# A change to a kernel

A Trainium2 kernel in Tile. Each change is traced through the code before it is run; then its result is given, and at the end why.

## The inputs

From the reference program:

~~~python
D_MODEL = 1024
BATCH = 1
SEQ = 256
DEPTH = 1
DEC_BATCH = 1
DEC_SEQ = 2048
PAST_LEN = 128
EPS = 1e-6
CHUNK = 64
GLA_HEADS = 4
GLA_DK = 32
GLA_DV = 64
GLA_RANK = 16
GLA_GATE_NORM = 16.0
GLA_QK = GLA_HEADS * GLA_DK
GLA_V = GLA_HEADS * GLA_DV
GLA_COLS = 2 * GLA_QK + 2 * GLA_V + 2 * GLA_RANK
RWKV_HEADS = 4
RWKV_HD = 64
RWKV_W = RWKV_HEADS * RWKV_HD
RWKV_W_RANK = 64
RWKV_A_RANK = 64
RWKV_G_RANK = 128
RWKV_LN_EPS = 64e-5
RWKV_COLS = 3 * RWKV_W + 2 * RWKV_W_RANK + 2 * RWKV_A_RANK + RWKV_G_RANK
SSD_HEADS = 8
SSD_HD = 64
SSD_INNER = SSD_HEADS * SSD_HD
SSD_STATE = 128
SSD_GROUPS = 2
SSD_CONV = 5
SSD_CONV_CH = SSD_INNER + 2 * SSD_GROUPS * SSD_STATE
SSD_COLS = SSD_INNER + SSD_CONV_CH + 2 * SSD_HEADS
D_MIX = GLA_V + RWKV_W + SSD_INNER
D_IN = GLA_COLS + RWKV_COLS + SSD_COLS
D_FF = -(-8 * D_MODEL // (3 * 256)) * 256
kernel_name = 'hybrid_gla_rwkv7_ssd_bidir_encoder'
~~~

The reference program's inputs, by name, type and shape:

~~~text
x_prompt: float32 [1, 256, 1024]
x_sample: float32 [1, 2048, 1024]
norm_mix: float32 [1, 1024]
w_in: float32 [1, 1024, 3504]
w_out: float32 [1, 1024, 1024]
gla_a_up: float32 [1, 2, 16, 128]
gla_a_bias: float32 [1, 2, 128]
gla_norm: float32 [1, 64]
rwkv_mu: float32 [1, 1152]
rwkv_w0: float32 [1, 2, 256]
rwkv_w_up: float32 [1, 2, 64, 256]
rwkv_a0: float32 [1, 2, 256]
rwkv_a_up: float32 [1, 2, 64, 256]
rwkv_g_up: float32 [1, 128, 256]
rwkv_k_k: float32 [1, 256]
rwkv_k_a: float32 [1, 256]
rwkv_r_k: float32 [1, 256]
rwkv_ln_g: float32 [1, 256]
rwkv_ln_b: float32 [1, 256]
ssd_conv_w: float32 [1, 5, 1024]
ssd_conv_b: float32 [1, 1024]
ssd_dt_bias: float32 [1, 2, 8]
ssd_A_log: float32 [1, 2, 8]
ssd_D: float32 [1, 8]
ssd_norm: float32 [1, 512]
norm_ffn: float32 [1, 1024]
ffn_gate: float32 [1, 1024, 2816]
ffn_up: float32 [1, 1024, 2816]
ffn_down: float32 [1, 2816, 1024]
final_norm: float32 [1024]
~~~

## The kernel

This version passes the check below. Parts that the changes do not touch are left out, as marked.

~~~python
from contextlib import ExitStack
import numpy as np
import concourse.bass as bass
import concourse.tile as tile
from concourse import mybir
F32 = mybir.dt.float32
F32R = mybir.dt.float32r
BF16 = mybir.dt.bfloat16
I8 = mybir.dt.int8
I32 = mybir.dt.int32
AF = mybir.ActivationFunctionType
ALU = mybir.AluOpType
PSUM = bass.MemoryType.PSUM
DRAM = bass.MemoryType.DRAM
P = 128
D = 1024
KD = D // P
DFF = 2816
FT = DFF // P
TB = 256
GS = 512
EPS = 1e-6
EM05 = float(np.exp(-0.5))
G_Q, G_K, G_V, G_G, G_A = 0, 128, 256, 512, 768
R0 = 800
S_Z, S_X, S_DT = 1952, 2464, 3488
def constants():
# ... lines 28 to 40 left out
    i64 = np.tile(np.eye(64, dtype=np.float32), (2, 1))
# ... lines 42 to 48 left out
    for b in (1, 2, 4, 8, 16, 32):
        low = (j // (2 * b) == t // (2 * b)) & ((j // b) % 2 == 1) & ((t // b) % 2 == 0)
        for n, x in ((f"w{b}f", low.T), (f"w{b}b", low)):
            ci.append(np.tile(x, (2, 1)).astype(np.float32))
# ... lines 53 to 57 left out
CF, CF_AT, CI, CI_AT = constants()
class Encoder:
    def __init__(self, ctx, tc, ins, y_prompt, y_sample):
# ... lines 61 to 66 left out
        pool = lambda n, b, **k: ctx.enter_context(tc.tile_pool(name=n, bufs=b, **k))
# ... lines 68 to 77 left out
    def tt(self, out, a, b, op, eng=None):
        (eng or self.nc.vector).tensor_tensor(out=out, in0=a, in1=b, op=op)
    def ts(self, out, a, s1, s2=None, op0=ALU.mult, op1=ALU.add, eng=None):
        e = eng or self.nc.vector
        if s2 is None:
            e.tensor_scalar(out=out, in0=a, scalar1=s1, scalar2=None, op0=op0)
        else:
            e.tensor_scalar(out=out, in0=a, scalar1=s1, scalar2=s2, op0=op0, op1=op1)
    def stt(self, out, a, s, b, op0, op1, eng=None):
        (eng or self.nc.vector).scalar_tensor_tensor(out=out, in0=a, scalar=s, in1=b, op0=op0, op1=op1)
    def act(self, out, in_, f, **k):
        self.nc.scalar.activation(out=out, in_=in_, func=f, **k)
    def copy(self, out, in_, eng):
        if eng == "a":
            self.nc.scalar.activation(out=out, in_=in_, func=AF.Copy)
        elif eng == "p":
            self.nc.gpsimd.tensor_copy(out=out, in_=in_)
        else:
            self.nc.vector.tensor_copy(out=out, in_=in_)
    def mm(self, out, lhsT, rhs, start=True, stop=True, tp=None, lax=False):
        self.nc.tensor.matmul(out, lhsT=lhsT, rhs=rhs, start=start, stop=stop, tile_position=tp, skip_group_check=lax)
    SLOT = {"av0": "b9", "av1": "b9x", "acc0": "b4a", "acc1": "b4b", "acc2": "b4c", "acc3": "b4d", "gate": "b4e",
# ... lines 100 to 103 left out
    FREE = {"N": "b4d", "T": "b4a", "gsq": "b9", "sth": "b4b", "sxd": "b9x"}
    def scan(self, out, mask, x):
        self.nc.vector.tensor_tensor_scan(out=out.rearrange("p a b -> p (a b)"), data0=mask[:].rearrange("p a b -> p (a b)"),
                                          data1=x, initial=0.0, op0=ALU.mult, op1=ALU.add)
    def m(self, shape, tag, dt=F32, bufs=1):
        slot = self.FREE.get(tag) if self.free else None
        slot = slot or self.SLOT.get(tag)
        if slot:
            tag, bufs = slot, 1
        self.uid = getattr(self, "uid", 0) + 1
        return self.mp.tile(shape, dt, tag=tag, name=f"{tag}_{self.uid}", bufs=bufs)
    def ps(self, pool, tag):
        self.uid = getattr(self, "uid", 0) + 1
        return pool.tile([P, 512], F32, tag=tag, name=f"{tag}_{self.uid}")
    def dense(self, wide=True):
        self.turn = (self.turn + wide) % 3
        return self.ps(self.gps, "g") if wide and self.turn == 0 else self.ps(self.dps, "d")
    def bc(self, ap, axis, n):
        a = ap.unsqueeze(axis)
        s = list(a.shape)
        s[axis] = n
        return a.to_broadcast(s)
    def setup(self):
        nc, ins, cp = self.nc, self.ins, self.cp
        o, w = CF_AT["ident"]
        ident = cp.tile([P, w], F32, name="ident")
# ... lines 130 to 132 left out
        self.rn = cp.tile([P, self.NT // P], F32, name="rn")
        dr = lambda s, n: self.dr.tile(s, F32, name=n, tag=n)
# ... lines 135 to 145 left out
    def setup_mixers(self):
        nc, ins, cp = self.nc, self.ins, self.cp
        o = CF_AT["ident"][1]
        cf = cp.tile([P, CF.shape[1] - o], F32, name="cf")
        nc.scalar.dma_start(out=cf[:], in_=ins["cf"][:, o:])
        self.c.update({n: cf[:, a - o:a - o + w] for n, (a, w) in CF_AT.items() if a >= o})
        ci = cp.tile([P, CI.shape[1]], I8, name="ci")
        cw = self.hp.tile([P, D], F32, tag="x", name="x", bufs=2)
# ... lines 154 to 156 left out
        def col(name, ap, n, scale=None):
            t = cp.tile([P, n], F32, name=name)
            with nc.allow_non_contiguous_dma(reason="parameters by channel"):
                nc.scalar.dma_start(out=t[:], in_=ap)
            return t
        def row(name, ap, n):
            t = cp.tile([P, n], F32, name=name)
            nc.scalar.dma_start(out=t[:], in_=ap.partition_broadcast(P))
            return t
        chan = lambda n: ins[n][0].rearrange("(t p) -> p t", p=P)
        self.mu = col("mu", chan("rwkv_mu"), 9)
        self.omu = cp.tile([P, 9], F32, name="omu")
        self.ts(self.omu[:], self.mu[:], -1.0, 1.0)
        self.hmu = cp.tile([P, 9], F32, name="hmu")
# ... lines 171 to 173 left out
        self.hw0 = cp.tile([P, 4], F32, name="hw0")
        self.ts(self.hw0[:], w0[:], 0.5)
        self.ha0 = cp.tile([P, 4], F32, name="ha0")
# ... lines 177 to 179 left out
        self.oka = cp.tile([P, 2], F32, name="oka")
# ... lines 181 to 184 left out
        self.wup = cp.tile([P, 256], F32, name="wup")
        nc.scalar.dma_start(out=self.wup[:], in_=ins["rwkv_w_up"][0].rearrange("d r c -> (d r) c"))
        self.aup = cp.tile([P, 256], F32, name="aup")
        nc.scalar.dma_start(out=self.aup[:], in_=ins["rwkv_a_up"][0].rearrange("d r c -> (d r) c"))
        self.gup = cp.tile([P, 256], F32, name="gup")
        nc.scalar.dma_start(out=self.gup[:], in_=ins["rwkv_g_up"][0])
        self.gla_up = cp.tile([32, 256], F32, name="gla_up")
# ... lines 192 to 195 left out
        self.gnorm = cp.tile([P, 1], F32, name="gnorm")
        for e in range(2):
            nc.scalar.dma_start(out=self.gnorm[64 * e:64 * e + 64, :], in_=ins["gla_norm"][0].rearrange("(p o) -> p o", o=1))
        cw = cp.tile([P, 8, 5], F32, name="cw")
# ... lines 200 to 202 left out
        self.cw = cp.tile([P, 8, 5], F32, name="cwh")
        self.ts(self.cw[:], cw[:], 0.5)
        cb = col("cb", chan("ssd_conv_b"), 8)
        self.cb = cp.tile([P, 8], F32, name="cbh")
# ... lines 207 to 209 left out
        self.A = cp.tile([P, 16], F32, name="Aneg")
# ... lines 211 to 214 left out
        def const(v, name):
            t = cp.tile([P, 1], F32, name=name)
            nc.vector.memset(t[:], v)
            return t
        self.k1 = const(1.0, "k1")
        self.m64 = cp.tile([P, 4, 64], BF16, name="m64")
        nc.vector.memset(self.m64[:], 1.0)
        nc.vector.memset(self.m64[:, :, 0:1], 0.0)
        self.m128 = cp.tile([P, 2, 128], BF16, name="m128")
        nc.vector.memset(self.m128[:], 1.0)
        nc.vector.memset(self.m128[:, :, 0:1], 0.0)
    def gain(self, name):
        if getattr(self, "gained", None) != name:
            self.gained, self.g = name, self.hp.tile([P, D], F32, tag="gain", name="gain")
            self.nc.gpsimd.dma_start(out=self.g[:], in_=self.ins[name][0].partition_broadcast(P))
        return self.g[:]
    def seq(self, b):
        return (0, self.Lp) if b * TB < self.Lp else (self.Lp, self.NT)
    def xrow(self, t):
        if t < self.Lp:
            return self.ins["x_prompt"][0, t:t + P, :], self.yp[0, t:t + P, :]
        t -= self.Lp
        return self.ins["x_sample"][0, t:t + P, :], self.ys[0, t:t + P, :]
    def panel(self, srcs, kt, pool=0):
        n = sum(w for _, w in srcs)
        nc, out = self.nc, []
        for k0 in range(0, kt, 4):
            kn = min(4, kt - k0)
            hi = self.wp.tile([P, 4, 256], F32R, tag="wh", name="wh", bufs=2)
            lo = self.wp.tile([P, 4, 256], F32R, tag="wl", name="wl", bufs=2)
            for j in range(0, kn, 2):
                raw = self.wp.tile([P, 2, 256], F32, tag="wr", name="wr", bufs=4)
# ... lines 247 to 251 left out
                self.copy(hi[:, j:j + 2, :n], raw[:, :, :n], "a")
                self.tt(lo[:, j:j + 2, :n], raw[:, :, :n], hi[:, j:j + 2, :n], ALU.subtract, nc.gpsimd if j == 2 and pool else None)
            out += [(hi[:, k], lo[:, k]) for k in range(kn)]
        return out
    def inv_rms(self, x, tag):
        ss = self.hp.tile([P, 4], F32, tag="ss", name="ss", bufs=2)
        for c in range(4):
            self.square(ss, c, x[:, 256 * c:256 * c + 256])
        return self.inv_rms4(ss, tag)
    def square(self, ss, c, x):
        junk = self.hp.tile([P, 256], BF16, tag="junk", name="junk")
        self.act(junk[:], x, AF.Square, accum_out=ss[:, c:c + 1])
    def inv_rms4(self, ss, tag, y=None):
        self.tt(ss[:, 0:2], ss[:, 0:2], ss[:, 2:4], ALU.add)
        self.tt(ss[:, 0:1], ss[:, 0:1], ss[:, 1:2], ALU.add)
        return self.rsqrt(ss[:, 0:1], 1.0 / D, tag, y)
    def rsqrt(self, x, scale, tag, y=None):
        t = self.hp.tile([P, 2], F32, tag=tag, name=tag, bufs=2)
        y, t = t[:, 0:1] if y is None else y, t[:, 1:2]
        self.newton(x, x, y, t, scale, EPS)
        return y
    def newton(self, s, x, y, t, scale, eps, wide=None):
        self.ts(x, s, scale, eps)
        self.ts(y.bitcast(I32), x.bitcast(I32), -0.5, float(0x5F3759DF))
        for i in range(3):
            self.tt(t, y, y, ALU.mult)
            self.stt(t, t, -0.5, x, ALU.mult, ALU.mult)
            out = y
            if wide is not None and i == 2:
                out, t, y = wide, *(self.bc(a, 2, wide.shape[2]) for a in (t, y))
            self.stt(out, t, 1.5, y, ALU.add, ALU.mult)
    def head_rs(self, sq, pool, tag, scale, eps):
        ps = self.ps(pool, tag)
        one = self.c["blk"].rearrange("p (h n) -> p h n", n=64)[:, :, 0]
        for i in range(4):
            self.mm(ps[:, 2 * i:2 * i + 2], sq[:, i // 2, i % 2 * P:(i % 2 + 1) * P], one)
        r = self.m([P, 3, 8], "hr", bufs=2)
        x, y, t = r[:, 0], r[:, 1], r[:, 2]
        w = sq[:].rearrange("p t n -> p (t n)")
        self.newton(ps[:, 0:8], x, y, t, scale, eps, w.rearrange("p (h n) -> p h n", n=64))
        for i in range(4):
            self.mm(ps[:, i * P:(i + 1) * P], w[:, i * P:(i + 1) * P], self.c["ident"])
        return ps[:].rearrange("p (t n) -> p t n", t=2)
    def norm_T(self, src, g, hT, i, rs=None):
        h = self.hp.tile([P, D], F32, tag="x", name="x", bufs=2)
# ... lines 297 to 301 left out
        def half(q):
            ps = self.ps(self.dps, "d")
            for k in range(4):
                self.nc.tensor.transpose(ps[:, k * P:(k + 1) * P], h[:, (4 * q + k) * P:(4 * q + k + 1) * P], self.c["ident"])
            v, ks = ps[:].rearrange("p (k n) -> p k n", k=4), slice(4 * q, 4 * q + 4)
            self.copy(hT[0][:, ks, cols], v, "a")
            self.tt(hT[1][:, ks, cols], v, hT[0][:, ks, cols], ALU.subtract)
        return half
    def new_hT(self):
        return [self.hp.tile([P, KD, GS], F32R, tag=f"hT{i}", name=f"hT{i}") for i in range(2)]
    def acc3(self, ps, lhs, rhs, kt):
        for k in range(kt):
            for a, b in ((0, 0), (0, 1), (1, 0)):
                self.mm(ps, lhs(k, a), rhs(k, b), start=k == 0 and a + b == 0, stop=k == kt - 1 and a == 1)
    def evac(self, out, in_):
        self.flip += 1
        self.copy(out, in_, "a" if self.flip % 2 else "v")
    def in_chan(self, hT, t0, n, cols, dst):
        w = self.ins["w_in"][0]
        pan = self.panel([(w[:, o:o + c], c) for o, c in cols], KD, 1)
        c0 = 0
        for dram, idx, rows in dst:
            ps = self.ps(self.dps, "d")
            self.acc3(ps[:rows, :n], lambda k, a: pan[k][a][:, c0:c0 + rows], lambda k, a: hT[a][:, k, :n], KD)
            ev = self.hp.tile([P, GS], F32, tag="ev", name="ev", bufs=3)
            self.evac(ev[:rows, :n], ps[:rows, :n])
            self.nc.sync.dma_start(out=dram[:rows, idx, t0:t0 + n], in_=ev[:rows, :n])
            c0 += rows
    def tok(self, lhs, pan, i, kt, wide=True):
        ps = self.dense(wide)
        self.acc3(ps[:, :256], lambda k, a: lhs[a][:, k, i * P:(i + 1) * P], lambda k, a: pan[k][a], kt)
        return ps[:, :256]
    def in_tok(self, hT, t0, n, off, dst, d0):
        pan = self.panel([(self.ins["w_in"][0][:, off:off + 256], 256)], KD, 1)
        for i in range(n // P):
            ps = self.tok(hT, pan, i, KD, False)
            ev = self.hp.tile([P, GS], F32, tag="ev", name="ev", bufs=3)
            self.evac(ev[:, :256], ps)
            self.nc.sync.dma_start(out=dst[t0 + i * P:t0 + (i + 1) * P, d0:d0 + 256], in_=ev[:, :256])
    def normed(self, t0, n, gain, src, rs=None):
        hT = self.new_hT()
        with self.tc.high_priority(offset=3000):
            for i in range(n // P):
                half = self.norm_T(src(t0 + i * P), gain, hT, i, rs and rs[t0 + i * P])
                half(0)
                half(1)
        return hT
# ... lines 349 to 352 left out
            return
        for i in range(4):
            self.in_chan(hT, t0, n, [(R0 + 256 * i, 256)], [(self.d_rk, 2 * i, P), (self.d_rk, 2 * i + 1, P)])
            yield
        self.in_chan(hT, t0, n, [(R0 + 1024, 128), (G_A, 32), (S_DT, 16)], [(self.d_rk, 8, P), (self.d_gl, 4, 48)])
        yield
        for i in range(4):
            self.in_chan(hT, t0, n, [(S_X + 256 * i, 256)], [(self.d_xb, 2 * i, P), (self.d_xb, 2 * i + 1, P)])
            yield
        self.in_chan(hT, t0, n, [(G_Q, 256)], [(self.d_gl, 0, P), (self.d_gl, 1, P)])
        yield
        self.in_tok(hT, t0, n, G_V, self.d_v, 0)
        yield
        if part == 2:
            yield from self.in_gates(hT, t0, n)
    def in_gates(self, hT, t0, n):
        self.in_chan(hT, t0, n, [(G_G, 256)], [(self.d_gl, 2, P), (self.d_gl, 3, P)])
        yield
        for i in range(2):
            self.in_tok(hT, t0, n, S_Z + 256 * i, self.d_z, 256 * i)
            yield
    def load_halo(self, t, dram, n, b, h):
        lo, hi = self.seq(b)
        a0, a1 = max(lo, b * TB - h), min(hi, b * TB + TB + h)
        o = a0 - (b * TB - h)
        self.nc.sync.dma_start(out=t[:, :, o:o + a1 - a0], in_=dram[:, :n, a0:a1])
        if o:
            self.nc.gpsimd.memset(t[:, :, 0:o], 0.0)
        e = o + a1 - a0
        if e < TB + 2 * h:
            self.nc.gpsimd.memset(t[:, :, e:TB + 2 * h], 0.0)
    def rwkv_prep(self, b):
        nc = self.nc
        p = self.m([P, 9, 260], "b9")
        pv = p[:, :, 0:258]
        self.load_halo(pv, self.d_rk, 9, b, 1)
        x = self.m([P, 9, 256], "b9x")
        self.tt(x, pv[:, :, 0:256], pv[:, :, 2:258], ALU.add)
        pc = pv[:, :, 1:257]
        for i in range(9):
            self.act(pc[:, i], pc[:, i], AF.Identity, scale=self.omu[:, i:i + 1])
            self.stt(x[:, i], x[:, i], self.hmu[:, i:i + 1], pc[:, i], ALU.mult, ALU.add)
        r, k, v = x[:, 0:2], x[:, 2:4], x[:, 4:6]
        self.act(x[:, 6], x[:, 6], AF.Tanh)
        self.act(x[:, 8], x[:, 8], AF.Tanh, scale=0.5)
        self.ts(x[:, 8], x[:, 8], 0.5, 0.5)
        sw, sa = self.m([P, 4, 256], "b4a"), self.m([P, 4, 256], "b4b")
        for dst, up, src, bias in ((sw, self.wup, 6, self.hw0), (sa, self.aup, 7, self.ha0)):
            for d in range(2):
                ps = self.ps(self.sps, "s")
                for t in range(2):
                    self.mm(ps[:, t * 256:(t + 1) * 256], up[64 * d:64 * d + 64, t * P:(t + 1) * P], x[64 * d:64 * d + 64, src])
                for t in range(2):
                    self.act(dst[:, 2 * d + t], ps[:, t * 256:(t + 1) * 256], AF.Tanh, scale=0.5, bias=bias[:, 2 * d + t:2 * d + t + 1])
        self.ts(sw[:], sw[:], -0.5 * EM05, -0.5 * EM05)
        self.ts(sa[:], sa[:], 0.5, 0.5)
        flat = p[:].rearrange("p a b -> p (a b)")
        cs = flat[:, 0:1024].rearrange("p (a b) -> p a b", a=16)
        for i in range(4):
            self.scan(cs[:, 4 * i:4 * i + 4], self.m64, sw[:, i])
        EP, EN = self.m([P, 16, 65], "b4d"), self.m([P, 16, 65], "b4e")
        for E, s in ((EP, 1.0), (EN, -1.0)):
            nc.gpsimd.memset(E[:, :, 0:1], 1.0)
            self.act(E[:, :, 1:65], cs, AF.Exp, scale=s)
        kn, sq = self.m([P, 2, 256], "b2a"), self.m([P, 2, 256], "psq")
        for t in range(2):
            self.act(kn[:, t], k[:, t], AF.Copy, scale=self.kk[:, t:t + 1])
        self.tt(sq[:], kn[:], kn[:], ALU.mult, self.nc.gpsimd)
        self.stt(kn[:], kn[:], -1.0, self.head_rs(sq, self.sps, "s", 1.0, 1e-12), ALU.mult, ALU.mult)
        kd = sw
        for t in range(2):
            self.act(kd[:].rearrange("p (d t) n -> p t d n", d=2)[:, t], sa[:].rearrange("p (d t) n -> p t d n", d=2)[:, t],
                     AF.Identity, scale=self.ka[:, t:t + 1], bias=self.oka[:, t:t + 1])
        for d in range(2):
            self.tt(kd[:, 2 * d:2 * d + 2], kd[:, 2 * d:2 * d + 2], k, ALU.mult)
            self.stt(sa[:, 2 * d:2 * d + 2], sa[:, 2 * d:2 * d + 2], -1.0, kn[:], ALU.mult, ALU.mult)
        c4 = lambda a: a.rearrange("p t (c n) -> p (t c) n", n=64)
        for d in (1, 0):
            if d:
                q = flat[:, 0:1032], flat[:, 1032:2056]
            else:
                q = self.m([P, 1032], "AR", bufs=2), self.m([P, 1024], f"BK{b % 2}")
            AR = q[0][:, 0:1024].rearrange("p (u s n) -> p u s n", u=8, s=2)
            BK = q[1][:, 0:1024].rearrange("p (u s n) -> p u s n", u=8, s=2)
            ep, en = EP[:, 8 * d:8 * d + 8], EN[:, 8 * d:8 * d + 8]
            if d == 0:
                ea, er, eb = ep[:, :, 0:64], ep[:, :, 1:65], en[:, :, 1:65]
            else:
                ea, er, eb = en[:, :, 1:65], en[:, :, 0:64], ep[:, :, 0:64]
            self.tt(AR[:, :, 0], c4(kn[:]), ea, ALU.mult)
            self.tt(AR[:, :, 1], c4(r), er, ALU.mult)
            self.tt(BK[:, :, 0], c4(sa[:, 2 * d:2 * d + 2]), eb, ALU.mult)
            self.tt(BK[:, :, 1], c4(kd[:, 2 * d:2 * d + 2]), eb, ALU.mult)
            self.copy(q[0][:, 1024:1032].unsqueeze(2), ep[:, :, 64:65], "p")
            if d:
                nc.scalar.dma_start(out=self.q_r[b][:], in_=flat[:, 0:2056])
        return q, x, sq
    def rwkv_values(self, b, x, sq):
        nc, r, k, v = self.nc, x[:, 0:2], x[:, 2:4], x[:, 4:6]
        gO = self.m([P, 2, 2, 256], "qo")
        ps = self.ps(self.cps, "c")
        for t in range(2):
            self.mm(ps[:, t * 256:(t + 1) * 256], self.gup[:, t * P:(t + 1) * P], x[:, 8])
        self.copy(gO[:, 1], ps[:].rearrange("p (t n) -> p t n", t=2), "a")
        for t in range(2):
            self.stt(sq[:, t], r[:, t], self.rk[:, t:t + 1], k[:, t], ALU.mult, ALU.mult)
        ps = self.ps(self.cps, "c")
        for t in range(2):
            self.mm(ps[:, t * 256:(t + 1) * 256], self.c["blk"], sq[:, t])
        self.tt(gO[:, 0], ps[:].rearrange("p (t n) -> p t n", t=2), v, ALU.mult)
        nc.scalar.dma_start(out=self.q_o[b][:, 512:1536], in_=gO[:].rearrange("p a t n -> p (a t n)"))
        UV = self.m([P, 4, 4, 64], "UV")
        for i in range(2):
            ps = self.ps(self.cps, "c")
            for c in range(2):
                for t in range(2):
                    nc.tensor.transpose(ps[0:64, c * 256 + t * P:c * 256 + (t + 1) * P],
                                        v[:, t, 64 * (2 * i + c):64 * (2 * i + c) + 64], self.c["ident"])
            self.copy(UV[64:128, 2 * i:2 * i + 2], ps[0:64, :].rearrange("p (c u n) -> p c u n", c=2, u=4), "a")
        nc.scalar.dma_start(out=self.q_v[b][:], in_=UV[64:128].rearrange("p c u n -> p (c u n)"))
        return UV
    def rwkv_local(self, q, d, N, T):
        nc = self.nc
        AR = q[0][:, 0:1024].rearrange("p (t c n) -> p t c n", t=2, c=4)
        BK = q[1][:].rearrange("p (t c n) -> p t c n", t=2, c=4)
        s = "fb"[d]
        SC, W, BKt = [], [], []
        for i in range(2):
            SC.append(self.m([P, 2, 2, 2, 128], f"SC{i}"))
            W.append(self.m([P, 4, 64], f"W{i}"))
            BKt.append(self.m([P, 2, 2, 2, 64], f"BKt{i}"))
        for e in range(2):
            nc.gpsimd.memset(N[64 * e:64 * e + 64, :, :, 64 - 64 * e:128 - 64 * e], 0.0)
        msk, mn = self.c["m" + s], self.c["lt" if d == 0 else "gt"]
        order = (0, 1) if d == 0 else (1, 0)
        for i in order:
            nc.gpsimd.tensor_copy(out=W[i][:], in_=self.bc(self.c["i64"], 1, 4))
            for e in range(2):
                ps = self.ps(self.sps, "s")
                for cc in range(2):
                    for t in range(2):
                        o = (2 * cc + t) * P
                        self.mm(ps[:, o:o + P], BK[64 * e:64 * e + 64, t, 2 * i + cc], AR[64 * e:64 * e + 64, t, 2 * i + cc])
                pv = ps[:].rearrange("p (c t n) -> p c t n", c=2, t=2)
                b2 = lambda a: self.bc(self.bc(a, 1, 2), 1, 2)
                h, cs, A = slice(64 * e, 64 * e + 64), slice(2 * i, 2 * i + 2), pv[0:64, :, :, 0:64]
                nc.vector.copy_predicated(out=W[i][h].rearrange("p (c t) n -> p c t n", c=2), mask=b2(self.ci["w1" + s][h]), data=A)
                self.tt(N[h, cs, :, h], A, b2(mn[0:64, 0:64]), ALU.mult)
                self.tt(SC[i][:, :, :, e], pv, b2(msk), ALU.mult)
        for e in range(2):
            ps, h = self.ps(self.sps, "s"), slice(64 * e, 64 * e + 64)
            for c in range(4):
                for t in range(2):
                    o = (2 * c + t) * 64
                    nc.tensor.transpose(ps[:, o:o + 64], BK[h, t, c], self.c["ident"][h, h])
            pv = ps[:].rearrange("p (i c t n) -> p i c t n", i=2, c=2, t=2)
            for i in order:
                self.copy(BKt[i][:, :, :, e], pv[:, i], "a")
        N = N.rearrange("p c t n -> p (c t) n")
        X = q[1][:, 0:1024].rearrange("p (u n) -> p u n", u=8)
        nc.gpsimd.memset(X, 0.0)
        fl = lambda a: a.rearrange("p u n -> p (u n)")
        def prod(L, us, R):
            ps = self.ps(self.sps, "s")
            for i, u in enumerate(range(us.start, us.stop)):
                for e in range(2):
                    h = slice(64 * e, 64 * e + 64)
                    self.mm(ps[h, i * 64:(i + 1) * 64], L[:, u, h], R[:, i])
            return ps[:, 0:256].rearrange("p (u n) -> p u n", u=4)
        for bl in (2, 4, 8, 16, 32):
            part = lambda a, k: a.rearrange("p u (g s n) -> p u g s n", s=2, n=bl)[:, :, :, k ^ d]
            tn = []
            for i in order:
                us = slice(4 * i, 4 * i + 4)
                nc.vector.transpose(out=fl(T[:, us]), in_=fl(W[i][:]))
                tn.append(prod(N, us, T[:, us]))
            for i, ps in zip(order, tn):
                us = slice(4 * i, 4 * i + 4)
                for e in range(2):
                    h = slice(64 * e, 64 * e + 64)
                    self.copy(part(X[h, us, h], 0), part(ps[h], 0), "a")
                nc.vector.copy_predicated(out=part(W[i][:], 1), mask=part(self.bc(self.ci[f"w{bl}{s}"], 1, 4), 1),
                                          data=part(prod(X, us, W[i][:]), 1))
        return AR, SC, BKt, W
    def rwkv_chain(self, d, q, UV, loc, S, put):
        AR = loc[0]
        WT = q[0][:, 1024:1032].rearrange("p (t c) -> p t c", t=2)
        pair = lambda a: a.rearrange("p (t n) -> p t n", t=2)
        units = [(t, e, slice(64 * e, 64 * e + 64), 2 * t + e) for t in range(2) for e in range(2)]
        chunk = lambda x, c: x[c // 2][:, c % 2].rearrange("p t e n -> p (t e) n")
        for i, c in enumerate(range(4) if d == 0 else range(3, -1, -1)):
            if i % 2 == 0:
                ps = self.ps(self.cps, "c")
                Z, U, Y = pair(ps[:, 0:128]), pair(ps[:, 128:256]), pair(ps[:, 256:512])
                ZV = self.m([P, 2, 2, 64], "Z")
                V = ps[:, 256:512].rearrange("p (c t n) -> p c t n", c=2, t=2)
                for k in (0, 1):
                    j = 2 * (c // 2) + k
                    for t, e, h, u in units:
                        self.mm(V[h, k, t], chunk(loc[1], j)[64:128, u, 0:64], UV[64:128, j, u])
                self.copy(ZV[:], V, "a")
            N, Zs = Z, ZV[:, c % 2]
            SC, BKt = chunk(loc[1], c), chunk(loc[2], c)
            W = loc[3][c // 2][:, 2 * (c % 2):2 * (c % 2) + 2]
            wt = WT[:, :, c:c + 1].to_broadcast([P, 2, 64])
            o = slice(64 * (c % 2), 64 * (c % 2) + 64)
            if d == 1:
                S2 = self.m([P, 2, 64], "S", bufs=4)
                self.tt(S2[:], S, wt, ALU.mult)
                S = S2[:]
            for t, e, h, u in units:
                self.mm(Z[h, t], AR[h, t, c, 0:64], S[h, t])
            for t, e, h, u in units:
                self.mm(Y[h, t, o], S[h, t], AR[h, t, c, 64:128], start=t == 0, stop=False, lax=True)
            self.tt(Zs, Z, Zs, ALU.add)
            for t, e, h, u in units:
                self.mm(U[h, t], W[h, t], Zs[h, t], start=False, lax=True)
            UVe = UV[0:64, c].rearrange("p (t e) n -> p t e n", e=2)
            self.copy(UVe[:, :, 0], U[0:64], "a")
            self.copy(UVe[:, :, 1], U[64:128], "v")
            for t, e, h, u in units:
                self.mm(N[h, t], BKt[:, u], UV[:, c, u], start=False, lax=True)
            for t, e, h, u in units:
                self.mm(Y[h, t, o], UV[:, c, u], SC[:, u, 64:128], start=False, lax=True)
            Sn = self.m([P, 2, 64], "S", bufs=4)
            self.tt(Sn[:], N, S, ALU.add)
            if d == 0:
                self.tt(Sn[:], Sn[:], wt, ALU.mult)
            S = Sn[:]
            if i % 2:
                put(slice(128 * (c // 2), 128 * (c // 2) + 128), Y)
        return S
    def gla_a(self, b, st):
        nc, S = self.nc, st["g"]
        p = self.m([P, 5, 256], "b9")
        ga, gb = self.m([P, 2, 2, 256], "ga"), self.m([P, 2, 2, 256], "gb")
        t0 = b * TB
        nc.sync.dma_start(out=p[:, 0:2], in_=self.d_gl[:, 0:2, t0:t0 + TB])
        nc.sync.dma_start(out=p[0:48, 4], in_=self.d_gl[0:48, 4, t0:t0 + TB])
        vt = self.m([P, 2, 256], "gv")
        nc.sync.dma_start(out=vt[:], in_=self.d_v[t0:t0 + TB, :].rearrange("(c p) n -> p c n", p=P))
        ps = self.ps(self.gps, "g")
        pv = ps[:].rearrange("p (d n) -> p d n", d=2)
        for d in range(2):
            self.mm(pv[:, d], self.gla_up[:, d * P:(d + 1) * P], p[0:32, 4])
        la, ab = ga[:, 0], ga[:, 1]
        for d in range(2):
            self.ts(la[:, d], pv[:, d], self.gb[:, d:d + 1], 0.0, ALU.add, ALU.min)
            self.act(ab[:, d], pv[:, d], AF.Abs, bias=self.gb[:, d:d + 1])
        self.act(ab, ab, AF.Exp, scale=-1.0)
        self.act(ab, ab, AF.Ln, bias=self.k1[:])
        self.tt(la, la, ab, ALU.subtract)
        cs = gb[:, 0].rearrange("p d (c n) -> p (d c) n", c=2)
        for d in range(2):
            self.scan(cs[:, 2 * d:2 * d + 2], self.m128, la[:, d])
        qg = self.m([P, 902], "qg")
        sc = self.m([P, 2, 4], "gsc")
        self.act(sc[:, 0].unsqueeze(2), cs[:, :, 63:64], AF.Exp, scale=1.0 / 16)
        self.act(sc[:, 1].unsqueeze(2), cs[:, :, 127:128], AF.Exp, scale=1.0 / 16)
        lm = self.m([P, 4], "glm")
        self.tt(lm[:].unsqueeze(2), cs[:, :, 127:128], cs[:, :, 63:64], ALU.subtract)
        self.act(lm[:], lm[:], AF.Exp, scale=1.0 / 16)
        self.copy(qg[:, 896:898], sc[:, 0, 2:4], "p")
        self.copy(qg[:, 898:900], sc[:, 1, 2:4], "p")
        self.copy(qg[:, 900:902], lm[:, 2:4], "p")
        D_ = gb[:, 1].rearrange("p d (c n) -> p (d c) n", c=2)
        mid = lambda a, o: cs[:, a:a + 2, 63:64].to_broadcast([P, 2, 128])
        self.tt(D_[:, 0:2], cs[:, 0:2], mid(0, 0), ALU.subtract)
        self.tt(D_[:, 2:4], cs[:, 2:4], la[:, 1].rearrange("p (c n) -> p c n", c=2), ALU.subtract)
        self.tt(D_[:, 2:4], D_[:, 2:4], mid(2, 0), ALU.subtract)
        xp, xn = la, ab
        self.act(xp, gb[:, 1], AF.Exp, scale=1.0 / 16)
        self.act(xn, gb[:, 1], AF.Exp, scale=-1.0 / 16)
        qd, kd = gb[:, 0], gb[:, 1]
        sc_q = float(32 ** -0.5)
        self.stt(qd[:, 0], p[:, 0], sc_q, xp[:, 0], ALU.mult, ALU.mult)
        self.stt(qd[:, 1], p[:, 0], sc_q, xn[:, 1], ALU.mult, ALU.mult)
        self.tt(kd[:, 0], p[:, 1], xn[:, 0], ALU.mult)
        self.tt(kd[:, 1], p[:, 1], xp[:, 1], ALU.mult)
        self.copy(qg[:, 512:768], qd[:, 1], "p")
        og = qg[:, 0:512].rearrange("p (t n) -> p t n", t=2)
        gP = self.m([P, 6, 128], "gP")
        for c in range(2):
            yield
            cc = slice(c * P, (c + 1) * P)
            Pm, kt = gP[:, 0:4], gP[:, 4:6]
            up = self.ps(self.gps, "g")
            for d in range(2):
                nc.tensor.transpose(up[:, (d + 1) * P:(d + 2) * P], kd[:, d, cc], self.c["ident"])
            self.copy(kt, up[:, P:3 * P].rearrange("p (d n) -> p d n", d=2), "v")
            for d in range(2):
                for h in range(4):
                    self.mm(up[32 * h:32 * h + 32, d * 64:d * 64 + 64], kt[:, d, 32 * h:32 * h + 32], vt[:, c, 64 * h:64 * h + 64], tp=(0, 32 * h))
            self.copy(qg[:, 768 + 64 * c:832 + 64 * c], up[:, 64:128], "a")
            Se = self.m([P, 64], "gSe", bufs=2)
            self.ts(Se[:], S, sc[:, 1, c:c + 1], eng=nc.gpsimd)
            Sn = self.m([P, 64], "gS", bufs=3)
            self.stt(Sn[:], up[:, 0:64], lm[:, c:c + 1], Se[:], ALU.mult, ALU.add)
            pf, pb = self.ps(self.gps, "g"), self.ps(self.gps, "g")
            qx = []
            for d, pp in ((0, pf), (1, pb)):
                qx.append(ga[:, d].rearrange("p c (h n) -> p (c h) n", h=2))
                self.tt(qx[d], self.bc(qd[:, d, cc], 1, 4), self.bc(self.c["hm"], 2, 128), ALU.mult, nc.gpsimd if d else None)
                self.mm(pp[:], kd[:, d, cc], ga[:, d].rearrange("p c n -> p (c n)"))
            self.copy(Pm, pf[:].rearrange("p (h n) -> p h n", h=4), "a")
            nc.vector.copy_predicated(out=Pm, mask=self.bc(self.ci["gt"], 1, 4), data=pb[:].rearrange("p (h n) -> p h n", h=4))
            Sm = self.m([P, 64], "gSm", bufs=2)
            self.ts(Sm[:], S, sc[:, 0, c:c + 1])
            O = self.ps(self.gps, "g")
            Ov = O[:, 0:256].rearrange("p (t n) -> p t n", t=2)
            for h in range(4):
                t, e = h // 2, h % 2
# ... lines 665 to 670 left out
    def gla_b(self, b, S):
# ... lines 672 to 677 left out
        for c in (1, 0):
# ... lines 679 to 681 left out
            O = self.ps(self.aps, "a")
            Ov = O[:, 0:256].rearrange("p (t n) -> p t n", t=2)
            qx = self.m([P, 4, 128], "gqxb")
            self.tt(qx[:], self.bc(qg[:, 512 + c * P:512 + (c + 1) * P], 1, 4), self.bc(self.c["hm"], 2, 128), ALU.mult, nc.gpsimd)
            for h in range(4):
                t, e = h // 2, h % 2
                self.mm(Ov[64 * e:64 * e + 64, t], Sm[:], qx[:, h])
            self.tt(o[:, :, cc], Ov, o[:, :, cc], ALU.add)
            Se = self.m([P, 64], "gSe", bufs=2)
            self.ts(Se[:], S, qg[:, 898 + c:899 + c], eng=nc.gpsimd)
            Sn = self.m([P, 64], "gS", bufs=3)
            self.stt(Sn[:], qg[:, 768 + 64 * c:832 + 64 * c], qg[:, 896 + c:897 + c], Se[:], ALU.mult, ALU.add)
            S = Sn[:]
        sq = self.m([P, 2, 256], "gsq")
        self.tt(sq[:], o, o, ALU.mult, nc.gpsimd)
        self.stt(sq[:], o, self.gnorm[:], self.head_rs(sq, self.aps, "a", 1.0 / 64, EPS), ALU.mult, ALU.mult)
        th = self.m([P, 2, 256], "gth")
# ... lines 699 to 753 left out
    def ssd_chunk(self, b, c, cc, xc, dt, da, dd, ex, cu, S, big):
# ... lines 755 to 769 left out
        ex, cu, f, r = ex[:, c], cu[:, c], da[:, c, 0:8], da[:, c, 8:16]
        cb = self.m([P, 2, 128], "scb")
        self.copy(cb[:].rearrange("p g n -> p (g n)"), cbp[:, 256:512], "a")
        G = part(0, 1024, 8)
        for g in range(2):
            hs = slice(4 * g, 4 * g + 4)
            wp = self.ps(self.aps, "a")
            sides = []
            for i, (tri, msk, src) in enumerate((("le", "gt", f), ("ge", "lt", r))):
                rh = part(1024 + 512 * i, 512, 4)
                self.tt(rh, self.bc(self.c[tri], 1, 4), self.bc(src[:, hs], 2, 128), ALU.mult, nc.gpsimd if i else None)
                sides.append((self.c[msk], rh))
            wv = wp[:].rearrange("p (h n) -> p h n", h=4)
            for q in range(2):
                for e in range(2):
                    o, (m, rh) = slice(64 * e, 64 * e + 64), sides[e ^ q]
                    if q:
                        self.mm(wv[o, :, o], m[:, o], rh[:, :, o], start=False)
                    else:
                        self.mm(wv[o], m[:, o], rh, stop=False)
            E = part(1024 if g else 512, 512, 4)
            self.act(E, wv, AF.Exp)
            for h in range(4):
                i = 4 * g + h
                self.act(G[:, i], self.c["le"], AF.Identity, scale=dd[:, c, i:i + 1], bias=dt[:, c, 8 + i:9 + i])
            self.tt(E, E, self.bc(cb[:, g], 1, 4), ALU.mult)
            self.tt(G[:, hs], G[:, hs], E, ALU.mult)
        yd = self.ps(self.aps, "a")
        for h in range(8):
            self.mm(yd[:, h * 64:(h + 1) * 64], G[:, h], xs[:, h])
        yo = self.ps(self.aps, "a")
        for g in range(2):
            self.mm(yo[:, g * 256:(g + 1) * 256], xc[:, 6 + g, cc], S[:, 4 * g:4 * g + 4].rearrange("p h n -> p (h n)"))
        yv = qs[:, 0:512].rearrange("p (h n) -> p h n", h=8)
        self.tt(yv, yo[:].rearrange("p (h n) -> p h n", h=8), self.bc(ex[:, 0:8], 2, 64), ALU.mult)
        self.tt(qs[:, 0:512], yd[:], qs[:, 0:512], ALU.add)
        xd = self.m([P, 8, 64], "sxd")
        self.tt(xd[:], xs[:], self.bc(self.sD[:], 2, 64), ALU.mult, nc.gpsimd)
        self.tt(yv, yv, xd[:], ALU.add, nc.gpsimd)
        self.copy(qs[:, 512:520], ex[:, 8:16], "p")
        nc.scalar.dma_start(out=self.q_s[2 * b + c][:, 1040:1296].rearrange("p (g n) -> p g n", g=2), in_=xc[:, 6:8, cc])
        self.copy(qs[:, 1032:1040], ex[:, 40:48], "p")
        Sn = None
        for d in range(2):
            xu = part(1024 if d else 1536, 512, 8)
            self.tt(xu, xs[:], self.bc(cu[:, 8 * d:8 * d + 8], 2, 64), ALU.mult, nc.gpsimd)
            up = self.ps(self.aps, "a")
            for g in range(2):
                self.mm(up[:, g * 256:(g + 1) * 256], Bt[:, g], xu[:, 4 * g:4 * g + 4].rearrange("p h n -> p (h n)"))
            if d == 0:
                Sn = self.m([P, 8, 64], "sS", bufs=2)
                self.tt(Sn[:], S, self.bc(ex[:, 32:40], 2, 64), ALU.mult, nc.gpsimd)
                self.tt(Sn[:], up[:].rearrange("p (h n) -> p h n", h=8), Sn[:], ALU.add)
            else:
                self.copy(qs[:, 520:1032], up[:], "a")
        nc.scalar.dma_start(out=self.q_s[2 * b + c][:, 0:1040], in_=qs[:])
        return Sn[:]
    def ssd_b(self, b, c, S):
        nc = self.nc
        qs = self.m([P, 1040], "qsb")
        nc.sync.dma_start(out=qs[:], in_=self.q_s[2 * b + c][:, 0:1040])
        C = self.m([P, 256], "sC")
        nc.sync.dma_start(out=C[:], in_=self.q_s[2 * b + c][:, 1040:1296])
        z = self.m([P, 512], "sz")
        nc.sync.dma_start(out=z[:], in_=self.d_z[b * TB + c * P:b * TB + (c + 1) * P, :])
        th = self.m([P, 512], "sth")
        self.act(th[:], z[:], AF.Tanh, scale=0.5)
        self.stt(z[:], th[:], 1.0, z[:], ALU.add, ALU.mult)
        yo = self.ps(self.aps, "a")
        for g in range(2):
            self.mm(yo[:, g * 256:(g + 1) * 256], C[:, g * P:(g + 1) * P], S[:, 4 * g:4 * g + 4].rearrange("p h n -> p (h n)"))
        t = self.m([P, 8, 64], "sxd")
        self.tt(t[:], yo[:].rearrange("p (h n) -> p h n", h=8), self.bc(qs[:, 512:520], 2, 64), ALU.mult)
        tv = t[:].rearrange("p h n -> p (h n)")
        self.tt(tv, tv, qs[:, 0:512], ALU.add)
        self.stt(tv, tv, 0.5, z[:], ALU.mult, ALU.mult)
        ss = self.m([P, 1], "sss")
        self.act(z[:], tv, AF.Square, accum_out=ss[:])
        self.stt(tv, tv, self.rsqrt(ss[:], 1.0 / 512, "srs"), self.snorm[:], ALU.mult, ALU.mult)
        Sn = self.m([P, 8, 64], "sS", bufs=2)
        self.tt(Sn[:], S, self.bc(qs[:, 1032:1040], 2, 64), ALU.mult, nc.gpsimd)
        self.tt(Sn[:], Sn[:], qs[:, 520:1032].rearrange("p (h n) -> p h n", h=8), ALU.add, nc.gpsimd)
        return tv, Sn[:]
    def zeros(self, shape, tag):
        t = self.m(shape, tag, bufs={"S": 4, "gS": 3, "sS": 2}[tag])
        self.nc.vector.memset(t[:], 0.0)
        return t[:]
    def states(self):
        return {"r": self.zeros([P, 2, 64], "S"), "g": self.zeros([P, 64], "gS"), "s": self.zeros([P, 8, 64], "sS")}
    def pass_a(self, b, st):
        q, x, sq = self.rwkv_prep(b)
        loc = self.rwkv_local(q, 0, self.m([P, 4, 2, 128], "NF")[:], self.m([P, 8, 64], f"BK{1 - b % 2}")[:])
        UV = self.rwkv_values(b, x, sq)
        y = self.m([P, 2, 256], "qy")
        st["r"] = self.rwkv_chain(0, q, UV, loc, st["r"], lambda o, Y: self.copy(y[:, :, o], Y, "a"))
        self.nc.scalar.dma_start(out=self.q_o[b][:, 0:512], in_=y[:].rearrange("p t n -> p (t n)"))
        both = {"g": self.gla_a(b, st), "s": self.ssd_a(b, st)}
        for n in "sgggss":
            next(both[n], None)
    def pass_b(self, b, st):
        nc = self.nc
        t0 = b * TB
        self.free = t0 >= self.last
        mix = [self.m([P, KD, TB], f"mix{i}", F32R) for i in range(2)]
        def put(k0, kn, src, cols):
            self.copy(mix[0][:, k0:k0 + kn, cols], src, "a")
            self.tt(mix[1][:, k0:k0 + kn, cols], src, mix[0][:, k0:k0 + kn, cols], ALU.subtract)
        oc = slice(0, TB)
        q = self.m([P, 1032], "AR", bufs=2), self.m([P, 1024], f"BK{b % 2 if self.free else 0}")
        nc.sync.dma_start(out=q[0][:], in_=self.q_r[b][:, 0:1032])
        nc.sync.dma_start(out=q[1][:], in_=self.q_r[b][:, 1032:2056])
        UV = self.m([P, 4, 4, 64], "UV")
        nc.sync.dma_start(out=UV[64:128].rearrange("p c u n -> p (c u n)"), in_=self.q_v[b][:])
        y = self.m([P, 2, 256], "qy")[:]
        nc.sync.dma_start(out=y.rearrange("p t n -> p (t n)"), in_=self.q_o[b][:, 0:512])
        gO = self.m([P, 2, 2, 256], "qo")
        nc.sync.dma_start(out=gO[:].rearrange("p a t n -> p (a t n)"), in_=self.q_o[b][:, 512:1536])
        loc = self.rwkv_local(q, 1, self.m([P, 4, 2, 128], "N")[:], self.m([P, 8, 64], "T")[:])
        st["r"] = self.rwkv_chain(1, q, UV, loc, st["r"], lambda o, Y: self.tt(y[:, :, o], Y, y[:, :, o], ALU.add))
        ps = self.ps(self.sps, "s")
        for t in range(2):
            self.mm(ps[:, t * 256:(t + 1) * 256], self.c["blk"], y[:, t])
        p2 = lambda a: a.rearrange("p (t n) -> p t n", t=2)
        self.stt(y, p2(ps[:]), -1.0 / 64, y, ALU.mult, ALU.add)
        sq = self.m([P, 2, 256], "b2a")
        self.tt(sq[:], y, y, ALU.mult, nc.gpsimd)
        self.tt(y, y, self.head_rs(sq, self.sps, "s", 1.0 / 64, 64e-5), ALU.mult)
        for t in range(2):
            self.stt(y[:, t], y[:, t], self.lng[:, t:t + 1], gO[:, 0, t], ALU.mult, ALU.add)
            self.stt(y[:, t], y[:, t], self.lnb[:, t:t + 1], gO[:, 1, t], ALU.add, ALU.mult)
        put(2, 2, y, oc)
        og, st["g"] = self.gla_b(b, st["g"])
        put(0, 2, og, oc)
        for c in (1, 0):
            tv, st["s"] = self.ssd_b(b, c, st["s"])
            ps = self.ps(self.aps, "a")
            for i in range(4):
                nc.tensor.transpose(ps[:, i * P:(i + 1) * P], tv[:, i * P:(i + 1) * P], self.c["ident"])
            put(4, 4, ps[:].rearrange("p (k n) -> p k n", k=4), slice(c * P, (c + 1) * P))
        return mix
    def out_proj(self, b, mix):
        nc, t0 = self.nc, b * TB
        ss = [self.hp.tile([P, 4], F32, tag="so", name="so", bufs=4) for _ in range(2)]
        for c in range(4):
            cs = slice(256 * c, 256 * c + 256)
            pan = self.panel([(self.ins["w_out"][0][:, cs], 256)], KD)
            for i in range(2):
                x = self.hp.tile([P, 256], F32, tag="ev", name="xo", bufs=3)
                nc.sync.dma_start(out=x[:], in_=self.xrow(t0 + i * P)[0][:, cs])
                self.tt(x[:], self.tok(mix, pan, i, KD, t0 >= self.Lp), x[:], ALU.add)
                nc.scalar.dma_start(out=self.d_x2[t0 + i * P:t0 + (i + 1) * P, cs], in_=x[:])
                self.square(ss[i], c, x[:])
        for i in range(2):
            self.rs2[t0 + i * P] = self.inv_rms4(ss[i], "rn", self.rn[:, t0 // P + i:t0 // P + i + 1])
    def ffn(self, t0, n, after=None, inside=False):
        nc, ins = self.nc, self.ins
        nt = n // P
        rows = lambda a: a.rearrange("p (c n) -> p c n", c=4)
        g = self.gain("norm_ffn")
        hT = self.ready.pop(t0, None) or self.normed(t0, n, g, lambda t: self.d_x2[t:t + P, :], self.rs2)
        if inside:
            av = [hT[i][:, 0:4, n:] for i in range(2)]
            acc = [rows(self.hp.tile([P, D], F32, tag="x", name="x", bufs=2)[:]) for _ in range(nt)]
        else:
            acc = [rows(self.m([P, D], f"acc{i}")[:]) for i in range(nt)]
        ss = [self.hp.tile([P, 4], F32, tag="sf", name="sf", bufs=4) for _ in range(nt)]
        for i in range(nt):
            nc.sync.dma_start(out=acc[i], in_=rows(self.d_x2[t0 + i * P:t0 + (i + 1) * P, :]))
        f0 = 0
        for fn in [2] + [4] * ((FT - 2) // 4):
            if not inside:
                av = [self.m([P, 4, GS], f"av{i}", F32R) for i in range(2)]
            for f in range(0, fn, 2):
                cs = slice((f0 + f) * P, (f0 + f + 2) * P)
                if inside:
                    gate = self.hp.tile([P, 2, n], F32, tag="ev", name="gate", bufs=3)
                else:
                    gate = self.m([P, 2, GS], "gate")
                for name in ("ffn_gate", "ffn_up"):
                    pan = self.panel([(ins[name][0][:, cs], 256)], KD)
                    for j in range(2):
                        ps = self.dense(not inside)
                        self.acc3(ps[:, :n], lambda k, a: pan[k][a][:, j * P:(j + 1) * P], lambda k, a: hT[a][:, k, :n], KD)
                        if name == "ffn_gate":
                            self.act(gate[:, j, :n], ps[:, :n], AF.Tanh, scale=0.5)
                            self.stt(gate[:, j, :n], gate[:, j, :n], 1.0, ps[:, :n], ALU.add, ALU.mult)
                        else:
                            self.stt(gate[:, j, :n], ps[:, :n], 0.5, gate[:, j, :n], ALU.mult, ALU.mult)
                            self.copy(av[0][:, f + j, :n], gate[:, j, :n], "a")
                            self.tt(av[1][:, f + j, :n], gate[:, j, :n], av[0][:, f + j, :n], ALU.subtract)
            for c in range(4):
                half = None
                if f0 + fn == FT and after and c < after[1] // P:
                    with self.tc.high_priority(offset=3000):
                        t = after[0] + c * P
                        ready = self.ready.get(after[0]) or self.ready.setdefault(after[0], self.new_hT())
                        half = self.norm_T(self.d_x2[t:t + P, :], g, ready, c, self.rs2[t])
                cs = slice(256 * c, 256 * c + 256)
                pan = self.panel([(ins["ffn_down"][0][f0 * P:(f0 + fn) * P, cs], 256)], fn)
                for i in range(nt):
                    self.tt(acc[i][:, c], self.tok(av, pan, i, fn, not inside), acc[i][:, c], ALU.add)
                    if f0 + fn == FT:
                        self.square(ss[i], c, acc[i][:, c])
                    if half and i * 2 % nt == 0:
                        with self.tc.high_priority(offset=3000):
                            half(i * 2 // nt)
            f0 += fn
            if f0 < FT:
                yield
        g = self.m([P, D], "gate")
        nc.gpsimd.dma_start(out=g[:], in_=ins["final_norm"].partition_broadcast(P))
        for i in range(nt):
            self.stt(acc[i], acc[i], self.inv_rms4(ss[i], "rf"), rows(g[:]), ALU.mult, ALU.mult)
            nc.scalar.dma_start(out=rows(self.xrow(t0 + i * P)[1]), in_=acc[i])
    def run(self):
        self.setup()
        prompt = [(t, min(GS, self.Lp - t)) for t in range(0, self.Lp, GS)]
        sample = [(t, min(GS, self.NT - t)) for t in range(self.Lp, self.NT, GS)]
        done, st, sb, self.rs2, self.ready = 0, None, None, {}, {}
        def first(end):
            nonlocal done, st
            while done < self.NB:
                lo, hi = self.seq(done)
                need = (done + 1) * TB
                if need > end or (need == end and need != hi):
                    break
                if done * TB == lo:
                    st = self.states()
                self.pass_a(done, st)
                done += 1
        def second(t0, n):
            nonlocal sb
            mix = None
            for b in range((t0 + n) // TB - 1, t0 // TB - 1, -1):
                if (b + 1) * TB == self.seq(b)[1]:
                    sb = self.states()
                if mix is not None:
                    self.out_proj(b + 1, mix)
                mix = self.pass_b(b, sb)
                self.free = False
                yield
            self.out_proj(t0 // TB, mix)
        def run(*steps):
            steps = list(steps)
            while steps:
                for s, k in list(steps):
                    for _ in range(k):
                        if next(s, steps) is steps:
                            steps.remove((s, k))
                            break
        def emit(steps, k=None):
            while (k is None or k > 0) and next(steps, steps) is not steps:
                k = k and k - 1
# ... lines 1023 to 1052 left out
_INS = ["x_prompt", "x_sample", "norm_mix", "w_in", "w_out", "gla_a_up", "gla_a_bias", "gla_norm",
# ... lines 1054 to 1056 left out
def build(inputs):
# ... lines 1058 to 1060 left out
    for name in _INS + ["cf", "ci"]:
        a = np.ascontiguousarray({"cf": CF, "ci": CI}[name] if name in ("cf", "ci") else inputs[name])
        arrays[f"in_{name}"] = a
        ins[name] = nc.dram_tensor(f"in_{name}", a.shape, mybir.dt.from_np(a.dtype), kind="ExternalInput").ap()
    outs = [nc.dram_tensor(n, inputs[x].shape, F32, kind="ExternalOutput").ap()
# ... lines 1066 to 1069 left out
def kernel(**inputs):
    from concourse.bass_utils import run_bass_kernel_spmd
    nc, arrays = build(inputs)
    r = run_bass_kernel_spmd(nc, [arrays], core_ids=[0])
    return r.results[0]["y_prompt"], r.results[0]["y_sample"]
~~~

## The check

Each version is built for the chip and then run in the instruction-level simulator with its race detector on. The run must end, and the outputs must be finite and agree with the reference within bounds. A version can fail by a data race, a semaphore race, a deadlock, NaN or inf, wrong values, a read of memory that it has not written, or a refusal by the build. The simulator fills memory that was never written with NaN and refuses most reads of bytes that still belong to an earlier tile. Tile gives a tile its slot at its first write; tiles of one tag take their slots in the order in which the code first writes them, while other ready work may be reordered; a deadlock over slots is found when the kernel is built.

## Change 1, to the kernel above

~~~diff
--- before.py
+++ after.py
@@ -462,6 +462,7 @@
         self.tt(gO[:, 0], ps[:].rearrange("p (t n) -> p t n", t=2), v, ALU.mult)
         nc.scalar.dma_start(out=self.q_o[b][:, 512:1536], in_=gO[:].rearrange("p a t n -> p (a t n)"))
         UV = self.m([P, 4, 4, 64], "UV")
+        nc.gpsimd.memset(UV[0:64], 0.0)
         for i in range(2):
             ps = self.ps(self.cps, "c")
             for c in range(2):
@@ -549,7 +550,7 @@
                 for k in (0, 1):
                     j = 2 * (c // 2) + k
                     for t, e, h, u in units:
-                        self.mm(V[h, k, t], chunk(loc[1], j)[64:128, u, 0:64], UV[64:128, j, u])
+                        self.mm(V[h, k, t], chunk(loc[1], j)[:, u, 0:64], UV[:, j, u])
                 self.copy(ZV[:], V, "a")
             N, Zs = Z, ZV[:, c % 2]
             SC, BKt = chunk(loc[1], c), chunk(loc[2], c)
@@ -879,6 +880,7 @@
         nc.sync.dma_start(out=q[0][:], in_=self.q_r[b][:, 0:1032])
         nc.sync.dma_start(out=q[1][:], in_=self.q_r[b][:, 1032:2056])
         UV = self.m([P, 4, 4, 64], "UV")
+        nc.gpsimd.memset(UV[0:64], 0.0)
         nc.sync.dma_start(out=UV[64:128].rearrange("p c u n -> p (c u n)"), in_=self.q_v[b][:])
         y = self.m([P, 2, 256], "qy")[:]
         nc.sync.dma_start(out=y.rearrange("p t n -> p (t n)"), in_=self.q_o[b][:, 0:512])
~~~

### Trace

1. The hunks, in order.
- Hunk 1, `rwkv_values`: adds a GpSimd memset of `UV[0:64]`, tag "UV", shape [128, 4, 4, 64] fp32, bufs=1, SBUF.
- Hunk 2, `rwkv_chain`: the `V` matmul takes `chunk(loc[1], j)[:, u, 0:64]` and `UV[:, j, u]` on partitions 0:128 instead of 64:128. It touches SC0/SC1, UV and columns 256:512 of the "c" PSUM tile.
- Hunk 3, `pass_b`: the same memset ahead of the DMA into `UV[64:128]`.

2. Legality. The memset targets SBUF, 64 partitions by 1024 fp32, which GpSimd may write. The matmul has lhsT [128, 64], rhs [128, 64] and output `V[h, k, t]` of [64, 64] at partition 0 or 64. Both operands start at partition 0, so the row position is 0 with K=128. The column position follows the output. M=64 equals the output partitions, and N=64 is under 512. No tile is added, so space is unchanged.

3. Are SC partitions 0:64 written before the new read? `self.tt(SC[i][:, :, :, e], pv, b2(msk), ALU.mult)` runs for e=0,1 and i in `order`, over all 128 partitions and columns. `pv` comes from `self.mm(ps[:, o:o + P], BK[...], AR[...])` with M=128 at o=0,128,256,384, so the bank is full. `msk` is defined in the left-out `constants`. It scales SC elementwise, and the passing run already consumes `SC[:, u, 64:128]` on all partitions. The block [0:64, 0:64] is `A` times the mask, and `A` also feeds `N` and `W`, so it is finite. Finite times zero gives zero.

4. Is `UV[0:64]` written at all without the chain? Only the memsets write it before the first read, so no NaN fill is reached. Whether it still holds zero at each V matmul is the question. The writers are `self.copy(UVe[:, :, 0], U[0:64], "a")` and `self.copy(UVe[:, :, 1], U[64:128], "v")`, with `UVe = UV[0:64, c]`.

5. d=0, c = 0,1,2,3.
- i=0, c=0: j=0,1. Nothing has been written since the memset, so both are zero. The trip then writes chunk 0.
- i=1, c=1: no V matmul. It writes chunk 1.
- i=2, c=2: j = 2*(2//2)+k = 2,3. Only chunks 0 and 1 hold U values, so 2 and 3 are zero.
- i=3: no V matmul.
The added half of the contraction contributes 0 each time.

6. d=1, c = 3,2,1,0.
- i=0, c=3: j=2,3, both zero. It writes chunk 3, and i=1 writes chunk 2.
- i=2, c=1: j=0,1, still zero, since chunks 1 and 0 are written at i=2 after V and at i=3.
`pass_b` allocates a new UV per block and hunk 3 clears it, so the previous block's U values do not carry over. V equals the old sum.

7. Ordering of read against later write. V reads `UV[:, j]` and the copies then overwrite `UV[0:64, c]`. Tile tracks this write-after-read on the tile. The data chain also forces it: V feeds `ZV`, `Zs`, `U`, then the copy. For the second chunk of a pair, `ZV[:]` is copied after all eight V matmuls. The memset to matmul edge is a tracked read-after-write between GpSimd and TensorE.

8. PSUM bits. All V matmuls keep `start=True`, and their outputs are unmoved. The Trainium skill, PSUM — Partial Sum Buffer, states that a first matmul clears the bits of the bank on the quadrants written. That depends on the output partitions, not on K. The later `start=True` Z and Y matmuls and the `start=False` U, N, Y matmuls meet the same bit state as before.

9. Row tiles in one bank. The same page warns that two TensorE writes from different row tiles of one tiling mode into one bank and quadrant collide. Before, V ran on rows 64:128 for both output halves, while Z for e=0 runs on rows 0:64 into partitions 0:64 of that bank. Now V spans all rows, so it shares rows with Z and stops being a disjoint row tile. `Y` overwrites V's columns only after the `ZV` copy, under the same edge as before. The exposure shrinks.

10. Slot deadlock? The memset is now the first write of UV in the code, so the single slot may be claimed on GpSimd. The previous UV's readers are the earlier chain's matmuls and the `q_v` store, all earlier in the code, and none depends on the new memset. Its GpSimd neighbours are the memsets of `N` and `X` and the `W` copies in `rwkv_local`. In `pass_a` these precede it. In `pass_b` they follow, and they only serve the current block. The `SLOT` table and the interleaving in `run` are partly left out. If "UV" shares a slot, its first-write order against other tiles of the tag is unchanged, because the memset sits directly at the allocation, next to the old first write. No GpSimd instruction reads `UV`, so no Q7 core reads bytes of it that another core wrote.

11. Weighing. No fault follows from the printed lines. The riskiest new access is the read of `UV[0:64, j]`, closed by `nc.gpsimd.memset(UV[0:64], 0.0)` in both callers and by `j = 2 * (c // 2) + k` naming only chunks not yet written. The residual risk is a scheduling cycle from the moved slot claim. The forecast is a pass.

Verdict before the run: it passes the check (chance of passing: 88 in 100).

### Result

The version passed the check. It also gave the right result on a Trainium2 chip.

## Why change 1 passed

A near version read memory that it had not written, or went out of bounds:

~~~text
RuntimeError: Attempt to read data for sbuf tensor UV_205_3372 (id: 417) accessed memory that's potentially conflicting with
  - UV_89_1793 (line 114, 
~~~

From that version to this one:

~~~diff
--- before.py
+++ after.py
@@ -881,4 +881,5 @@
         nc.sync.dma_start(out=q[1][:], in_=self.q_r[b][:, 1032:2056])
         UV = self.m([P, 4, 4, 64], "UV")
+        nc.gpsimd.memset(UV[0:64], 0.0)
         nc.sync.dma_start(out=UV[64:128].rearrange("p c u n -> p (c u n)"), in_=self.q_v[b][:])
         y = self.m([P, 2, 256], "qy")[:]
~~~

The widened matmul `self.mm(V[h, k, t], chunk(loc[1], j)[:, u, 0:64], UV[:, j, u])` now reads `UV[0:64, j]` before the chain has written it. The rule comes from the code and the check: each new `UV` tile must itself write those bytes before that read. `nc.gpsimd.memset(UV[0:64], 0.0)` does so in `rwkv_values` and in `pass_b`. `j = 2 * (c // 2) + k` names chunks 0,1 then 2,3 forward, and 2,3 then 0,1 backward, always ahead of the `UVe` copies, so the zeros are still there.

The weakest place is `pass_b`. It allocates a fresh tile on tag "UV", and its DMA fills only `UV[64:128]`. The near version lacks the memset there. Its message has `UV_205_3372` reading bytes that belong to `UV_89_1793`, an earlier tile of the same tag. The printed part of the message names no reading instruction; the reader is likely the first `V` matmul of `rwkv_chain` with d=1, at j=2. Those bytes likely held U values from an earlier chain. In the original kernel the slice `64:128` protected this matmul, and the other matmul reads, `UV[:, c, u]`, follow the `UVe` copies.

The trace in hindsight. Steps 4 to 6 decided it: the loops run by hand show both memsets ahead of the read, and `j` naming only chunks the chain has not yet written. Step 6 named the `pass_b` memset, the line the near version lacks. Step 3 rested on the left-out `constants` for `msk`; the pass settles that SC's block on partitions 0:64 is finite for these inputs. Step 10 rested on the partly left-out `SLOT` table and `run`; the build found no deadlock over slots. Step 9's claim that the exposure shrinks is an inference that no run measures, though the chip run gave the right result.

To carry over. When a matmul's contraction is widened to partitions that are meant to contribute zero, check every allocation of that operand's tile, in every caller, for a zero write before the first read. Then run the loop by hand to confirm that no later writer fills those bytes ahead of the read.
